# A change to a kernel

A Trainium2 kernel in raw Bass. Each change is traced through the code before it is run; then its result is given, and at the end why.

## The inputs

From the reference program:

~~~python
D_MODEL = 1024
BATCH = 1
SEQ = 256
DEPTH = 1
SB_HEADS = 8
SB_HEAD_DIM = 64
MLA_HEADS = 8
QK_NOPE_DIM = 64
QK_ROPE_DIM = 32
V_HEAD_DIM = 64
Q_LORA_RANK = 256
KV_LORA_RANK = 128
SB_WIDTH = SB_HEADS * SB_HEAD_DIM
MLA_WIDTH = MLA_HEADS * V_HEAD_DIM
D_MIX = SB_WIDTH + MLA_WIDTH
IN_COLS = 3 * SB_WIDTH + Q_LORA_RANK + KV_LORA_RANK + QK_ROPE_DIM
D_FF = 2816
CONV_WIDTH = 3
PLE_DIM = 256
Q_BLOCK = 128
ROPE_THETA = 10000.0
NORM_EPS = 1e-6
MAX_POS_OFFSET = 4096
CHUNK = 64
D_MIX_2 = D_MODEL
C_CONV = D_MIX_2 // 4
CONV_WIDTH_2 = 31
N_HEADS = 8
HEAD_DIM = 64
D_ATT = N_HEADS * HEAD_DIM
D_Q_LAT = 256
D_KV_LAT = 128
IDX_HEADS = 8
IDX_DIM = 64
TOPK_MAX = 256
C_POOL = D_MIX_2 // 4
POOL_WINDOWS = (2, 4, 8, 16)
POOL_GROUP = C_POOL // 4
N_GROUPS = 4
EXPERTS_PER_GROUP = 8
N_EXPERTS = N_GROUPS * EXPERTS_PER_GROUP
D_EXPERT = 512
MOE_BLOCK = 128
EPS = 1e-6
IN_SPLITS = (C_CONV, C_CONV, D_Q_LAT, D_KV_LAT, IDX_HEADS * IDX_DIM, IDX_DIM, IDX_HEADS, C_POOL)
def setup_inputs(seed=0):
    out = dict(first_inputs(seed))
    for name, value in second_inputs(seed + 1).items():
        if name != "x":
            out[name + "_2"] = value
    return out
def setup_inputs(seed=0):
    import zlib
    import numpy as np
    out = dict(_drawn_inputs(seed))
    spreads = {}
    factors = {'conv_b': 6.183,
     'g_ple_gate': 5.526,
     'b_ple_gate': 8.0,
     'norm1_g_2': 8.0,
     'conv_b_2': 52.749,
     'conv_ln_g_2': 8.0,
     'conv_ln_b_2': 50.986,
     'q_norm_g_2': 8.0,
     'kv_norm_g_2': 8.0,
     'w_uq_2': 3.159,
     'w_uk_2': 3.061,
     'pool_scale_2': 5.623,
     'norm2_g_2': 5.33,
     'router_g_b_2': 8.0,
     'router_e_b_2': 8.0}
    for name, (base, spread) in spreads.items():
        noise = np.random.default_rng([zlib.crc32(name.encode()), seed]).standard_normal(out[name].shape)
        drawn = base * np.exp(spread * noise) if base else spread * noise
        out[name] = __import__('jax').numpy.asarray(drawn.astype(out[name].dtype))
    for name, factor in factors.items():
        out[name] = (out[name] * factor).astype(out[name].dtype)
    return out
~~~

## The kernel

This version passes the check below. Parts that the changes do not touch are left out, as marked.

~~~python
import math
import concourse.bass as bass
from concourse import mybir
from contextlib import ExitStack
import numpy as np
F32 = mybir.dt.float32
F32R = mybir.dt.float32r
I32 = mybir.dt.int32
ALU = mybir.AluOpType
ACT = mybir.ActivationFunctionType
AX = mybir.AxisListType
S = 256
# ... lines 13 to 16 left out
BIG = 1e30
GONE = -3.4e38
# ... lines 19 to 37 left out
class Queue:
    def __init__(self, sem, serial=False):
        self.sem, self.count, self.items, self.serial = sem, 0, [], serial
    def __call__(self, fn, *waits, inc=1):
        if self.serial and self.count:
            waits += ((self.sem, self.count),)
        waits = tuple(list(w) if isinstance(w, list) else w for w in waits)
        self.items.append((waits, fn, self.sem if inc else None, 1))
        self.count += 1 if inc else 0
        return (self.sem, self.count)
    def dma(self, fn, sem, value, *waits):
        self.items.append((waits, fn, sem, 16))
        return (sem, value)
    def emit(self, eng):
        seen = {}
        def wait(w):
# ... lines 54 to 59 left out
            sem, v = w
            if v > seen.get(id(sem), 0):
                eng.wait_ge(sem, v)
                seen[id(sem)] = v
        for waits, fn, sem, by in self.items:
# ... lines 65 to 67 left out
            if sem is not None:
                ins.then_inc(sem, by)
def build(nc, A, out):
    with ExitStack() as ctx:
        def sb(name, shape, dt=F32):
            return ctx.enter_context(nc.sbuf_tensor(name, shape, dt))
        def sem(name):
            return ctx.enter_context(nc.semaphore(name))
        ring = sb("ring", [128, RING * SLOT])
        xT = sb("xT", [128, 2048])
# ... lines 78 to 80 left out
        sq = sb("sq", [128, 2048])
        yT = sb("yT", [128, 2048])
        with nc.sbuf_tensor("fr", [128, 17408], F32R) as fr:
            pass
        ar = sb("ar", [128, 17408])
        cols = sb("cols", [128, NCOLS])
        con = sb("con", [128, NCON])
        flag = sb("flag", [128, 1], I32)
        rb = sb("rb", [128, 2, S])
        sd = sb("sd", [128, 2, S])
        misc = sb("misc", [128, 304])
        ps = ctx.enter_context(nc.psum_tensor("ps", [128, 8, 512], F32))
        pe, act, dve = (Queue(sem(f"s_{n}")) for n in ("pe", "act", "dve"))
        pool = Queue(sem("s_pool"), serial=True)
        sp = Queue(None)
        s_ring = [sem(f"s_ring{i}") for i in range(RING)]
        s_out = sem("s_out")
        def load(name, dst, src, *waits):
            return sp.dma(lambda e: e.dma_start(dst, src), sem(f"s_{name}"), 16, *waits)
# ... lines 100 to 105 left out
        def tile(buf, k, o=0):
            return buf[:, o + k * S:o + (k + 1) * S]
        def bank(b, lo=0, hi=512):
            return ps[:, b, lo:hi]
# ... lines 110 to 112 left out
        class Slot:
            def __init__(self, src, n, extra=None):
                if extra is not None:
                    name, places, waits = extra
                    self.i, self.parts, s_, lo = None, [], sem(f"s_{name}"), 0
# ... lines 118 to 130 left out
            def ap(self, lo, n):
                if self.i is None:
                    for a, b, m in self.parts:
                        if a <= lo and lo + n <= b:
                            return m[:, lo - a:lo - a + n]
                return self.mem[:, lo:lo + n]
            def free(self, token):
                if self.i is not None:
                    freed[self.i] = token
        def stream(name, j, n=SLOT, extra=None):
            return Slot(A[name][j][:, 0:n], n, extra)
        read = [None] * 8
# ... lines 143 to 147 left out
        def mm(o, l, r, start, stop, *waits, inc=0):
            return pe(lambda e: e.matmul(o, l, r, start=start, stop=stop, skip_group_check=True), *waits, inc=inc)
        def chain(o, pairs, *waits, first=True):
            n = len(pairs)
            for k, p in enumerate(pairs):
                t = mm(o, p[0], p[1], first and k == 0, k == n - 1, list(waits) if k == 0 else None,
                       p[2] if len(p) > 2 else None, inc=int(k == n - 1))
            return t
        def a_copy(o, i, *w, scale=1.0):
            return act(lambda e: e.activation(o, i, ACT.Copy, scale=scale), *w)
        def a_fn(o, i, f, *w, **kw):
            return act(lambda e: e.activation(o, i, f, **kw), *w)
        def v_copy(o, i, *w):
            return dve(lambda e: e.tensor_copy(o, i), *w)
        def v_tt(o, a, b, op, *w):
            return dve(lambda e: e.tensor_tensor(o, a, b, op), *w)
        def v_ts(o, a, s1, s2, op0, op1, *w):
            if op1 is None:
                return dve(lambda e: e.tensor_scalar(o, a, s1, None, op0), *w)
            return dve(lambda e: e.tensor_scalar(o, a, s1, s2, op0, op1), *w)
        def v_stt(o, a, s, b, op0, op1, *w):
            return dve(lambda e: e.scalar_tensor_tensor(out=o, in0=a, scalar=s, in1=b, op0=op0, op1=op1), *w)
# ... lines 170 to 183 left out
        ident, ntri, ones = cn("ident"), cn("ntri"), cn("ones")
        eps = misc[:, 0:1]
        t_eps = dve(lambda e: e.memset(misc[:, 0:1], EPS))
        def norm_scale(src, nt, dim, which, *waits, at=0, b=None):
            t = a_fn(sq[:, at:at + nt * S], src, ACT.Square, *waits)
# ... lines 189 to 206 left out
        def token_sums(b, squares, which):
            t = group_sums(b, squares, which)
            for j in range(2):
                t2 = mm(ps[:, b, S + j:S + j + 1], sd[:, which, 128 * j:128 * j + 128], ones[:, 0:1], True, True, t, inc=j)
            return t2
        def apply_norm(dst, src, gain, nt, r, t_r, *waits, at=0):
            out_t = []
            for k in range(nt):
                out_t.append(v_stt(tile(dst, k, at), tile(src, k), gain(k), r, ALU.mult, ALU.mult, t_r, d_cols, *waits))
# ... lines 216 to 254 left out
        for name, add, dst in (("sin", 0.0, sinT), ("cos", 0.25, cosT)):
# ... lines 256 to 301 left out
        read[1] = t_rc = v_ts(rcol, ps[:, 1, 0:2], 1.0 / 128, None, ALU.mult, None, t)
# ... lines 303 to 361 left out
        mod = misc[:, 256:304]
        t_mod, part_of = [], {}
# ... lines 364 to 388 left out
        chain(bank(bq, 0, S), tiles_of(w, 0, ncol=448), w.ready, read[bq])
        t1 = chain(bank(bq, S, 512), tiles_of(w, 128, ncol=448))
        chain(bank(bk, 0, S), tiles_of(w, 256, ncol=448), read[bk])
        t2 = chain(ps[R2, bkr, 0:S], tiles_of(w, 384, ncol=448, width=64), read[bkr])
        w.free(t2)
        lat = yT
        read[bq] = t1 = v_tt(by(lat[:, 0:512], S), by(bank(bq), S), wide(rx0, 2), ALU.mult, t1, t_rx)
        read[bk] = tk = v_tt(lat[:, 512:768], bank(bk, 0, S), rx0, ALU.mult, t2)
# ... lines 397 to 400 left out
        read[bkr] = tb
# ... lines 402 to 470 left out
        read[OB[1]] = a_copy(oT[:, 512:1024], bank(OB[1]), pv_done[3])
        t_osb.append(a_fn(ar[:, 512:1024], oT[:, 512:1024], ACT.Square, read[OB[1]]))
        def softmax_heads(score_pair, mask_pair, scale, v, t_vv, bufs, small, fill=None):
# ... lines 474 to 476 left out
            def part1(i):
# ... lines 478 to 483 left out
                t1 = dve(lambda e: e.tensor_reduce(m[:, 0:2], s2[:, :, 0:128], AX.X, ALU.max), t, ptok.get(i - 2))
                t2 = dve(lambda e: e.tensor_reduce(m[:, 2:4], s2[:, :, 128:384], AX.X, ALU.max), t)
# ... lines 486 to 558 left out
        def row_scale(b, nt, at, dim, c, *waits):
            for j in range(2):
                for k in range(nt):
                    o = at + k * S + 128 * j
                    t = mm(ps[:, b, j:j + 1], sq[:, o:o + 128], ones[:, 0:1], j == 0 and k == 0, k == nt - 1, *waits,
                           inc=int(j == 1 and k == nt - 1))
            return row_root(b, dim, c, t)
        def row_root(b, dim, c, t, at=0):
            m = misc[:, c:c + 4]
            read[b] = t = a_fn(m[:, 0:2], ps[:, b, at:at + 2], ACT.Sqrt, t, t_eps, bias=eps, scale=1.0 / dim)
            return m[:, 2:4], dve(lambda e: e.reciprocal(m[:, 2:4], m[:, 0:2]), t)
        def over_rows(b, r, *waits):
            for j in range(2):
                t = mm(bank(b, 128 * j, 128 * j + 128), r[:, j:j + 1].broadcast_to([128, 128]), ident, True, True, *waits, inc=j)
            return t
        part, fac, mt, dg = misc[:, 56:60], misc[:, 72:78], yT, rb[:, 0, :]
        def token_square(j, n, src, *waits):
            i = 2 * j + n
            return a_fn(sq[:, 512 * i:512 * i + 512], src, ACT.Square, *waits, accum_out=part[:, i:i + 1])
        def token_diagonal(j, *waits, beside=None):
            t = v_tt(fac[:, j:j + 1], part[:, 2 * j:2 * j + 1], part[:, 2 * j + 1:2 * j + 2], ALU.add, *waits)
# ... lines 580 to 584 left out
        def leave(j, n, b, t, t_sq, t_mt, t_dg, *waits):
            i = 2 * j + n
            t_sq[j, n] = token_square(j, n, bank(b), t)
            def copy():
                read[b] = t_mt[j, n] = v_copy(mt[:, 512 * i:512 * i + 512], bank(b), t_sq[j, n], *waits)
# ... lines 590 to 627 left out
        XH, XL, FH, FL, WP = 0, 2048, 4096, 9728, 15360
        def split(src, hi, lo, low, *waits):
            t = a_copy(hi, src, *waits)
# ... lines 631 to 640 left out
        t_sq, t_mt, t_dg = {}, {}, {}
# ... lines 642 to 648 left out
        TB = (6, 7, 0, 1)
        tt = [to_features(j, TB, t_dg[j], t_mt[j, 0], t_mt[j, 1]) for j in range(2)]
        t_x = add_turned(TB, lambda k: col("g_post_mix", k), tt)
        sqd = [x_square(i, t_x) for i in range(4)]
# ... lines 653 to 664 left out
        read[3] = th
# ... lines 666 to 668 left out
        def activate(j, bs, t):
            bufs = []
            for half in range(2):
                b, o, yu = bs[half], 1024 * (j % 2) + 512 * half, []
                for i in range(2):
                    f = 2 * j + i + 22 * half
                    y, u = yT[:, o + S * i:o + S * i + S], ps[:, b, S * i:S * i + S]
                    t1 = a_fn(y, u, ACT.Identity, t, conv_prev[j % 2], d_cols, scale=col("conv_w", 88 + f),
                              bias=col("conv_b", f))
                    yu.append((f, y, u, t1))
                t2 = [t1, t1]
# ... lines 680 to 689 left out
            t1 = a_fn(g, g, ACT.Gelu_apprx_tanh, tg_)
            yield
            t1 = p_tt(g, g, v, ALU.mult, t1, tv_)
            yield
            t1 = split(g, fr[:, FH + 512 * j:FH + 512 * j + 512], fr[:, FL + 512 * j:FL + 512 * j + 512], p_tt, t1)
# ... lines 695 to 720 left out
        d_p = sp.dma(lambda e: e.dma_start(ar[:, pT:pT + 512], A["pT"]), sem("s_p"), 16, t_up)
        d_b = sp.dma(lambda e: e.dma_start(ar[:, brow:brow + 1024], A["brow"]), sem("s_b"), 16, t_up)
# ... lines 723 to 730 left out
        t_sq, t_mt, t_dg = {}, {}, {}
# ... lines 732 to 761 left out
        TB = (0, 1, 2, 3)
        tt = [to_features(j, TB, t_dg[j], t_mt[j, 0], t_mt[j, 1]) for j in range(2)]
# ... lines 764 to 768 left out
        sqd = [x_square(i, t_x) for i in range(4)]
        mod_slot(8)
        ZB = {(0, 0): 6, (1, 0): 7, (0, 1): 0, (1, 1): 1}
        t_gz, t_sq, t_dg = {}, {}, {}
# ... lines 773 to 803 left out
        TB = (2, 3, 6, 7)
        tt = [to_features(j, TB, t_dg[j], t_mt[j, 0], t_mt[j, 1]) for j in range(2)]
        t_x = add_turned(TB, lambda k: col("g_post_ple", k), tt)
        sqd = [x_square(i, t_x) for i in range(4)]
# ... lines 808 to 811 left out
        def modulated(part_scale, part_shift, gain):
            gc = misc[:, 64:72]
# ... lines 814 to 826 left out
        ut = ar[:, utri:utri + 128]
        t_ut = p_tt(ut, ones, ntri, ALU.add, t_x)
# ... lines 829 to 839 left out
        read[1] = tg = a_fn(gate, bank(1), ACT.Sigmoid, t, t_x)
        upad = ar[:, up:up + 572].rearrange("p (c t) -> p c t", t=286)
        read[0] = t_u = v_tt(upad[:, :, 30:286], by(bank(0), S), by(gate, S), ALU.mult, tg, t, t_z)
        acc = [ar[:, cacc + S * c:cacc + S * c + S] for c in range(2)]
        t_c = [v_ts(acc[0], upad[:, 0, 0:S], col("conv_k2", 0), col("conv_b2", 0), ALU.mult, ALU.add, t_u, d_cols)]
        for k in range(1, 31):
            t_c[0] = v_stt(acc[0], upad[:, 0, k:k + S], col("conv_k2", k), acc[0], ALU.mult, ALU.add, t_c[0])
        t_c.append(a_fn(acc[1], upad[:, 1, 0:S], ACT.Identity, t_u, d_cols, scale=col("conv_k2", 31), bias=col("conv_b2", 1)))
        t_cp = {}
        def taps(lo, hi):
            for k in range(lo, hi):
                o = ar[:, wT + S * (k % 6):wT + S * (k % 6) + S]
                t = a_fn(o, upad[:, 1, k:k + S], ACT.Copy, t_cp.get(k - 6), scale=col("conv_k2", 31 + k))
# ... lines 853 to 856 left out
        for j in range(2):
            b = 2 + j
            chain(bank(b, 0, S), tiles_of(w, 256 * j), w.ready, read[b])
            t = chain(bank(b, S, 512), tiles_of(w, 256 * j + 128))
            read[b] = a_copy(ar[:, qi + 512 * j:qi + 512 * j + 512], bank(b), t)
            t_qi.append(read[b])
            taps(11 + 8 * j, 19 + 6 * j)
        w.free(t)
        w = stream("win2", 2)
        t = chain(ps[0:72, 4, 0:S], tiles_of(w, 0, width=72), w.ready, read[4])
        ki, wit = ar[:, kiT:kiT + S], ar[64:72, wiT:wiT + S]
        a_copy(ki[0:64, :], ps[0:64, 4, 0:S], t)
        t_wt = a_copy(wit, ps[64:72, 4, 0:S], t, scale=512 ** -0.5)
        read[4] = t_ki = a_copy(ki[64:128, :], ps[0:64, 4, 0:S], t)
        wi = misc[:, 80:96]
        for j in range(2):
            t = mm(ps[:, 5, 8 * j:8 * j + 8], wit[:, 128 * j:128 * j + 128], ident[64:72, 64:72], True, True, t_wt, read[5], inc=j)
        read[5] = t_wi = a_copy(wi, ps[:, 5, 0:16], t)
        t_sc = None
        t_relu = {}
        for i in range(4):
# ... lines 878 to 883 left out
            t = a_fn(as2(rl), two(b), ACT.Relu, t, t_relu.get(i - 2))
            read[b] = read[b + 1] = t
            taps(25 + i, 26 + i)
            for par in range(2):
                h = 2 * i + par
                tn = []
                for lo, hi, c in ((0, 128, 0), (128, 384, 1)):
# ... lines 891 to 893 left out
                    if h == 0:
                        tn.append(v_ts(o, x, s_, 0.0, ALU.mult, ALU.add, t, t_wi))
                    else:
                        tn.append(v_stt(o, x, s_, o, ALU.mult, ALU.add, t, t_sc))
                t_sc = tn
            t_relu[i] = t_sc
# ... lines 900 to 902 left out
        t = dve(lambda e: e.memset(far, OUTSIDE), t_sc)
        wk = ar[:, work:work + 384]
        t = v_copy(wk, sc, t)
        tw = [t, t]
        m8 = misc[:, 96:112]
        def top_rounds(n):
            for _ in range(n):
                for c, (lo, hi) in enumerate(((0, 128), (128, 384))):
                    x, m = wk[:, lo:hi], m8[:, 8 * c:8 * c + 8]
                    tw[c] = dve(lambda e, x=x, m=m: e.max(m, x), tw[c])
                for c, (lo, hi) in enumerate(((0, 128), (128, 384))):
                    x, m = wk[:, lo:hi], m8[:, 8 * c:8 * c + 8]
                    tw[c] = dve(lambda e, x=x, m=m: e.match_replace(x, m, x, GONE), tw[c])
        top_rounds(4)
        for j in range(2):
            t1 = chain(bank(4, S * j, S * j + S), tiles_of(w, 128 + 128 * j), read[4])
        t2 = chain(bank(6, 0, S), tiles_of(w, 384), read[6])
        w.free(t2)
        read[4] = t1 = a_copy(yT[:, 0:512], bank(4), t1)
        tq = a_fn(sq[:, 0:512], yT[:, 0:512], ACT.Square, t1)
        read[6] = tk = a_copy(yT[:, 512:768], bank(6, 0, S), t2)
        tk2 = a_fn(sq[:, 512:768], yT[:, 512:768], ACT.Square, tk)
        w_u = stream("win2", 3, 2048)
        for j in range(2):
            t = chain(bank(7, S * j, S * j + S), tiles_of(w_u, 128 * j, ncol=256), w_u.ready, read[7])
            if j == 0:
                rq, t_rq = row_scale(5, 2, 0, 256, 116, tq, read[5])
                rk_, t_rk = row_scale(0, 1, 512, 128, 120, tk2, read[0])
        w_u.free(t)
        top_rounds(3)
        puv = ar[:, pu:pu + 544].rearrange("p (c t) -> p c t", t=272)
        read[7] = t_pu = a_copy(puv[:, :, 16:272], by(bank(7), S), t, t_z3)
        t = over_rows(5, rq, t_rq, read[5])
        t_cq = []
        for k in range(2):
            t_cq.append(v_stt(tile(ar, k, cqn), tile(yT, k), col("q_norm", k), bank(5, 0, S), ALU.mult, ALU.mult, t, t1))
        read[5] = t_cq[-1]
        t = over_rows(0, rk_, t_rk, read[0])
        read[0] = t_ckv = v_stt(ar[:, ckvn:ckvn + S], yT[:, 512:768], col("kv_norm"), bank(0, 0, S), ALU.mult, ALU.mult, t, tk)
        top_rounds(1)
        ma = ar[:, madd:madd + 384]
        t_ma = v_ts(ma, wk, -3.3e38, -BIG, ALU.is_ge, ALU.mult, tw)
        t_mu = chain(bank(1, 0, S), [(ones, tile(ar, k, cacc)) for k in range(2)], t_c, read[1])
        mu = rb[:, 0, :]
        read[1] = t = a_copy(mu, bank(1, 0, S), t_mu, scale=1.0 / 256)
        cvec = ar[:, cacc:cacc + 512]
        t_d = p_tt(by(cvec, S), by(cvec, S), wide(mu, 2), ALU.subtract, t)
        t_dq = a_fn(sq[:, 768:1280], cvec, ACT.Square, t_d)
# ... lines 951 to 953 left out
        for j in range(2):
            b = 4 if j == 0 else 6
            for n in range(2):
                t = chain(bank(b, n * S, n * S + S),
                          [(w.ap(UQ + k * 512 + 256 * j + 128 * n, 128), tile(ar, k, cqn), t_cq[k]) for k in range(2)], w.ready, read[b])
            read[b] = a_copy(ar[:, qu + 512 * j:qu + 512 * j + 512], bank(b), t)
            t_qu.append(read[b])
        rc, t_rc = row_scale(1, 2, 768, 256, 124, t_dq, read[1])
        for i in range(4):
            b = (7, 5, 4, 6)[i]
            for par in range(2):
                h = 2 * i + par
                t = chain(bank(b, par * S, par * S + S), [(w.ap(UK + 128 * h, 128), tile(ar, i, qu), t_qu[i // 2])], read[b])
            read[b] = a_copy(ar[:, qabs + 512 * i:qabs + 512 * i + 512], bank(b), t)
            t_qa.append(read[b])
        t_vd = []
        for j in range(2):
            b = (7, 5)[j]
            t = chain(bank(b), [(ar[:, ckvn + 128 * j:ckvn + 128 * j + 128], w.ap(UV, 512), t_ckv)], read[b])
            read[b] = a_copy(ar[:, vd + 512 * j:vd + 512 * j + 512], bank(b), t)
            t_vd.append(read[b])
        rw, pw = ar[:, rwo:rwo + 288], ar[:, pwo:pwo + 256]
        pool(lambda e, w=w: e.tensor_copy(rw, w.mem[:, RW:RW + 288]), w.ready)
        t_rw = pool(lambda e, w=w: e.tensor_copy(pw, w.mem[:, RW + 288:RW + 544]), w.ready)
        w.free([t, t_rw])
        t = over_rows(1, rc, t_rc, read[1])
        read[1] = t_dn = v_tt(by(cvec, S), by(cvec, S), wide(bank(1, 0, S), 2), ALU.mult, t, t_d)
        t_mix = []
        for c in range(2):
            t_mix.append(a_fn(tile(yT, c), acc[c], ACT.Silu, t_dn, t_cq, scale=col("ln_g", c), bias=col("ln_b", c)))
        def pview(o, c):
            return ar[:, o:o + 272 * c].rearrange("p (c t) -> p c t", t=272)
        t2 = p_tt(pview(p2, 2)[:, :, 16:272], puv[:, :, 16:272], puv[:, :, 15:271], ALU.add, t_pu)
        t4 = p_tt(pview(p4, 2)[:, :, 16:272], pview(p2, 2)[:, :, 16:272], pview(p2, 2)[:, :, 14:270], ALU.add, t2)
# ... lines 988 to 997 left out
        pmv = by(ar[:, pmx:pmx + 512], S)
        t_pm = p_tt(pmv, pmv, puv[:, :, 16:272], ALU.subtract, tpm)
        gc = misc[:, 48:56]
        t_gc = v_stt(gc, mod[:, 32:40], 1.0, col("norm2_g", 0, 8), ALU.add, ALU.mult, t_mod)
        sh = mod[:, 24:32]
        rwg = ar[:, ctmp:ctmp + 288]
        rw3 = rw.rearrange("p (k n) -> p k n", n=36)
        t_rwg = p_tt(rwg.rearrange("p (k n) -> p k n", n=36), rw3,
                     gc.rearrange("p (k o) -> p k o", o=1).broadcast_to([128, 8, 36]), ALU.mult, t_rw, t_gc, t_u)
        rbias = ar[:, rbo:rbo + 36]
        def dsa_scores(i, b):
            for par in range(2):
                q = qabs + S * (2 * i + par)
                mm(ps[:, b + par, 0:128], ar[:, q:q + 128], ar[:, ckvn:ckvn + 128], True, True,
                   t_qa[i], t_ckv, read[b], read[b + 1])
                t = mm(ps[:, b + par, 128:384], ar[:, q + 128:q + 256], ar[:, ckvn:ckvn + 256], True, True, inc=1)
            return t
        def dsa_mask(i, b, s, t, t_free):
            m2 = ma.rearrange("p (o n) -> p o n", o=1).broadcast_to([128, 2, 384])
            t = v_tt(as2(s), two(b), m2, ALU.add, t, t_free, t_ma)
            read[b] = read[b + 1] = t
            return t
        w_2 = [stream("wout2", j) for j in range(2)]
        mixed, started = [None] * 8, set()
        def wout2(i, ks, last=False):
            b = 4 + i
            for n in range(2):
                for k in ks:
                    t = mm(bank(b, n * S, n * S + S), w_2[i // 2].ap(k * 512 + 256 * (i % 2) + 128 * n, 128), tile(yT, k),
                           b not in started, last and k == ks[-1], w_2[i // 2].ready, mixed[k], read[b],
                           inc=int(n == 1 and k == ks[-1]))
                    started.add(b)
            return t
        def dsa_fill(i):
            if i == 0:
                for k in range(8):
                    t = mm(ps[:, 4, 0:36], sh[:, k:k + 1].broadcast_to([128, 128]), rw3[:, k, :], k == 0, k == 7,
                           t_mod, t_rw, read[4], inc=int(k == 7))
                read[4] = v_tt(rbias, ps[:, 4, 0:36], col("router_b", 0, 36), ALU.add, t, d_cols)
                t_rb.append(read[4])
            elif i == 1:
                for c in range(2):
                    t = chain(bank(5, S * c, S * c + S), [(pw[:, 128 * c:128 * c + 128], tile(ar, c, pmx), t_pm)], t_rw, read[5])
                t_arena.append(t)
                for c in range(2):
                    mixed[c] = t_mix[c]
                    mixed[6 + c] = a_fn(tile(yT, 6 + c), bank(5, S * c, S * c + S), ACT.Copy, t, t_dn, scale=col("pool_scale", c))
                read[5] = mixed[7]
            elif i in (2, 3):
                wout2(0, (0, 1) if i == 2 else (6, 7))
            elif i in (4, 5):
                wout2(1, (0, 1) if i == 4 else (6, 7))
        t_rb, t_arena = [], []
        OB = (6, 7)
        t_at = []
        for j, t in enumerate(softmax_heads(dsa_scores, dsa_mask, 0.125, vd, t_vd,
                              [[pair(o, i) for i in range(2)] for o in (sA, wT)], small, dsa_fill)):
            read[OB[j]] = a_copy(yT[:, 512 + 512 * j:1024 + 512 * j], bank(OB[j]), t, t_ckv)
            mixed[2 + 2 * j] = mixed[3 + 2 * j] = read[OB[j]]
# ... lines 1057 to 1097 stand in the diff
            nonlocal go
            o = ar[:, go:go + 2 * n].rearrange("p (j n) -> p j n", n=n)
            go += 2 * n
            return o
        def rmax(x, *t):
            m = alloc(1)
            return m, dve(lambda e: e.tensor_reduce(m[:, :, 0], x, AX.X, ALU.max), *t)
        def bc(m, n):
            return m.broadcast_to([128, 2, n])
        def first_max(p, n, t):
            m, t = rmax(p, t)
            k = alloc(n)
            t1 = v_tt(k, p, bc(m, n), ALU.is_equal, t)
            rv = cn("rev")[:, 0:n].rearrange("p (o n) -> p o n", o=1).broadcast_to([128, 2, n])
            t1 = v_tt(k, k, rv, ALU.mult, t1)
            m2, t1 = rmax(k, t1)
            return m, k, v_tt(k, k, bc(m2, n), ALU.is_equal, t1), t
        t = [v_stt(lg[:, j, :], ps[:, LG, 36 * j:36 * j + 36], r_h[:, j:j + 1], rbias, ALU.mult, ALU.add, t_lg, t_rh, t_rb, t_arena)
             for j in range(2)]
        read[LG] = t
        gm, goh, t, t_gm = first_max(lg[:, :, 0:4], 4, t)
        dg = alloc(4)
        t_dg = v_tt(dg, lg[:, :, 0:4], bc(gm, 4), ALU.subtract, t_gm)
        t_dg = a_fn(dg, dg, ACT.Exp, t_dg)
        def four(ap):
            return ap.rearrange("p j (g e) -> p j g e", e=8)
# ... lines 1124 to 1151 stand in the diff
            o = base + 256 * (g % 2)
            return ar[:, o:o + 256].rearrange("p (j n) -> p j n", j=2)
        def choose(g):
            t_S[g] = []
            for j in range(2):
                o = choice(S_, g)[:, j, :].rearrange("p (e c) -> p e c", c=32)
                kb = key[:, j, 4 * g:4 * g + 4].rearrange("p (e o) -> p e o", o=1).broadcast_to([128, 4, 32])
# ... lines 1159 to 1183 stand in the diff
                o, x = (choice(base, g)[:, j, :].rearrange("p (e c) -> p e c", c=32) for base in (SG, S_))
# ... lines 1185 to 1191 stand in the diff
        more = {7 + i: (f"more{i}", places, t_arena) for i, places in enumerate(free_at)}
        av, aT, ysb, st = 1536, 2048, 2560, 3584
        sl = aT
        W1, W2_ = bank(0), bank(1)
        t_xg, t_used = {}, {}
        t_sl = t_av = t_aT = t_y = t_st = None
        p_aT = p_w2 = p_cmb = None
        G2ROW, FROW = 5888, 6912
        t_rows = []
        def over_tokens():
            for j in range(2):
                for k in range(8):
                    mm(ps[:, YB[2 * j + k // 4], 128 * (k % 4):128 * (k % 4) + 128], xT[:, k * S + 128 * j:k * S + 128 * j + 128],
                       ident, False, False, tt[k])
        def spread_row(o, c):
            for n in range(2):
                b = 2 + n
                for k in range(4 * n, 4 * n + 4):
                    t = mm(bank(b, 128 * (k % 4), 128 * (k % 4) + 128), c[:, k:k + 1].broadcast_to([128, 128]), ident, True, True,
                           t_mod, read[b], inc=int(k % 4 == 3))
                read[b] = a_copy(ar[:, o + 512 * n:o + 512 * n + 512], bank(b), t)
                t_rows.append(read[b])
        def gather(g, n):
            b = 2 + n
            for c in range(4):
# ... lines 1217 to 1223 stand in the diff
                x = ps[:, b, 128 * c:128 * c + 128]
                if n:
                    t1 = a_fn(o, x, ACT.Identity, t, t_used.get(g - 2), t_gc, scale=gc[:, k:k + 1], bias=sh[:, k:k + 1])
                else:
# ... lines 1228 to 1235 stand in the diff
        for g in range(NE // 4):
            x0 = 1024 * (g % 2)
            if g + 1 < NE // 4:
                choose(g + 1)
                weigh(g + 1)
            for hbk in range(2):
# ... lines 1242 to 1252 stand in the diff
                    t_sl = a_fn(ar[:, sl:sl + 512], W1, ACT.Silu, t, t_av, p_w2)
                    read[0] = t_sl
            t_used[g] = t
            read[1] = t_av = v_tt(ar[:, av:av + 512], ar[:, sl:sl + 512], W2_, ALU.mult, t, t_sl, p_aT)
            if g == 0:
                spread_row(G2ROW, mod[:, 40:48])
            elif g + 1 < NE // 4:
                gather(g + 1, 0)
            for k in range(4):
                t = pe(lambda e, k=k: e.transpose(ps[:, 0, 128 * k:128 * k + 128], ar[:, av + 128 * k:av + 128 * k + 128], ident),
                       t_av, read[0], inc=int(k == 3))
            p_aT = t
            read[0] = t_aT = a_copy(ar[:, aT:aT + 512], bank(0), t, p_w2)
            for j in range(2):
                t = pe(lambda e, j=j, g=g: e.transpose(ps[:, 1, 128 * j:128 * j + 128], choice(SG, g)[:, j, :], ident),
                       t_SG[g], read[1], inc=j)
            t_turned[g] = t
            read[1] = t_st = v_copy(ar[:, st:st + S], bank(1, 0, S), t, p_cmb)
            for k in range(4):
                w = expert_slot(12 * g + 8 + k)
                for n in range(2):
                    for q in range(4):
                        t = mm(ps[32 * q:32 * q + 32, 2 + n, :], ar[:, aT + 128 * k + 32 * q:aT + 128 * k + 32 * q + 32],
                               w.ap(1024 * q + 512 * n, 512), k == 0, k == 3, w.ready, t_aT, read[2 + n],
                               inc=int(n == 1 and q == 3))
                w.free(t)
            p_w2 = t
            ty = []
            for n in range(2):
                o = 512 * n
                read[2 + n] = v_tt(ar[:, ysb + o:ysb + o + 512], bank(2 + n), ar[:, G2ROW + o:G2ROW + o + 512], ALU.mult, t, t_rows, p_cmb)
                ty.append(read[2 + n])
            t_sum = {}
            for n in range(2):
                for j in range(2):
                    t_sum[j, n] = mm(bank(YB[2 * j + n]), ar[:, st + 128 * j:st + 128 * j + 128],
                                     ar[:, ysb + 512 * n:ysb + 512 * n + 512], g == 0, g == NE // 4 - 1, ty[n], t_st,
                                     read[YB[2 * j + n]] if g == 0 else None, inc=1)
            p_cmb = t_sum[1, 1]
            if g == 0:
                gather(1, 0)
            if g + 1 < NE // 4:
                gather(g + 1, 1)
            if g == 1:
                over_tokens()
            if g == 2:
                spread_row(FROW, col("final_g", 0, 8))
        main = (pe, act, dve, pool, sp)
        others = [Queue(sem(f"o_{n}")) for n in ("pe", "act", "dve")]
        o_ring = [sem(f"o_ring{i}") for i in range(RING)]
        def overflow(pe, act, dve, sp):
            uses, freed, turn = [0] * RING, [None] * RING, [0]
            def slot(j):
                i = turn[0] % RING
                turn[0] += 1
                uses[i] += 1
                dst = ring[:, i * SLOT:(i + 1) * SLOT]
                return i, sp.dma(lambda e: e.dma_start(dst, A["exps"][j]), o_ring[i], 16 * uses[i], freed[i])
            def omm(o, l, r, start, stop, *waits, inc=0):
# ... lines 1312 to 1315 left out
            for i, b in enumerate(YB):
                t_kept = act(lambda e, i=i, b=b: e.activation(ar[:, kept + 512 * i:kept + 512 * i + 512], bank(b), ACT.Copy))
            t = dve(lambda e: e.scalar_tensor_tensor(out=G, in0=key, scalar=32.0, in1=G, op0=ALU.is_ge, op1=ALU.mult))
            for j in range(2):
                t2 = pe(lambda e, j=j: e.transpose(ps[0:32, 0, 128 * j:128 * j + 128], G[:, j, :], ident), t, inc=j)
            gTt = ar[0:32, gT:gT + S]
            t_gT = act(lambda e: e.activation(gTt, ps[0:32, 0, 0:S], ACT.Copy), t2)
            rd[0] = t_gT
            for n in range(4):
                for c in range(4):
                    y = yT[:, 512 * n + 128 * c:512 * n + 128 * c + 128]
                    t = pe(lambda e, n=n, c=c, y=y: e.transpose(ps[:, n, 128 * c:128 * c + 128], y, ident),
                           rd[0] if n == 0 else None, inc=int(c == 3))
                for c in range(4):
                    k = 4 * (n % 2) + c
                    o, x = hT[:, k * S + 128 * (n // 2):k * S + 128 * (n // 2) + 128], ps[:, n, 128 * c:128 * c + 128]
                    t_gT = rd[n] = act(lambda e, o=o, x=x, k=k: e.activation(o, x, ACT.Identity, scale=gc[:, k:k + 1],
                                                                          bias=sh[:, k:k + 1]), t)
            t_gr, t_gb, t_a2, t_sl = [None] * 2, [None] * 2, [None] * 2, [None] * 2
            for ex in range(NE):
# ... lines 1336 to 1340 left out
                t_gr[p] = t = omm(bank(3, 0, S), ones[0:32, :], gr, True, True, t, rd[3], inc=1)
                rd[3] = t_gbc = act(lambda e, gb=gb: e.activation(gb, bank(3, 0, S), ACT.Copy), t, t_gb[p])
                acts = []
                hs = []
                for hbk in range(2):
                    for s_ in range(4):
                        i, rdy = slot(12 * (ex // 4) + 4 * hbk + s_)
                        for m in range(4):
                            for kk_ in range(2):
                                k = 2 * s_ + kk_
                                o = i * SLOT + 1024 * q + 512 * kk_ + 128 * m
                                t = omm(ps[:, m // 2, (m % 2) * S:(m % 2) * S + S] if hbk == 0 else
                                        ps[:, 2 if m < 2 else 3, (m % 2) * S:(m % 2) * S + S],
                                        ring[:, o:o + 128], tile(hT, k), k == 0 and m % 2 == 0, k == 7,
                                        rdy, rd[m // 2 + 2 * hbk], t_gbc, inc=int(m == 3 and kk_ == 1))
                        freed[i] = t
                    hs.append(t)
                for m in range(4):
# ... lines 1359 to 1361 left out
                    t1 = act(lambda e, s2=s2, m=m, c=c: e.activation(s2, ps[:, m // 2, c:c + S], ACT.Silu), hs, t_sl[0])
                    rd[m // 2] = t1
                    t1 = dve(lambda e, s2=s2, a_=a_, m=m, c=c: e.tensor_tensor(a_, s2, ps[:, 2 + m // 2, c:c + S], ALU.mult), t1, t_a2[p])
                    rd[2 + m // 2] = t1
                    acts.append(dve(lambda e, a_=a_, gb=gb: e.tensor_tensor(a_, a_, gb, ALU.mult), t1))
# ... lines 1367 to 1377 left out
            for m in range(8):
                o, y, g2 = tile(xT, m), ps[:, YB[m // 2], (m % 2) * S:(m % 2) * S + S], mod[:, 40 + m:41 + m]
                t = dve(lambda e, o=o, y=y, g2=g2: e.tensor_scalar(o, y, g2, None, ALU.mult), t)
            for j in range(2):
                for n in range(2):
                    b = YB[2 * j + n]
                    omm(bank(b), ident, ar[:, kept + 1024 * j + 512 * n:kept + 1024 * j + 512 * n + 512], True, False, t, t_kept)
                    for c in range(4):
                        o = (4 * n + c) * S + 128 * j
                        t2 = omm(bank(b, 128 * c, 128 * c + 128), xT[:, o:o + 128], ident, False, True, inc=int(c == 3))
            return t2
        ends = [(q.sem, q.count) for q in (pe, act, dve, pool)]
# ... lines 1390 to 1392 left out
        def branch(mine, over):
            def run(e):
                e.wait_ge(*t_flag)
                reg = e.alloc_register()
                e.reg_load(reg, flag[0:1, 0:1])
                with e.If_ne(reg, 0):
                    for s_, n in ends:
                        e.wait_ge(s_, n)
                    over.emit(e)
                    e.wait_ge(*t_end)
            mine.items.append(((), run, None, 0))
        for mine, over in ((pe, o_pe), (act, o_act), (dve, o_dve), (sp, o_sp)):
            branch(mine, over)
        part, whole = misc[:, 116:120], misc[:, 120:126]
        act(lambda e: e.preload_act_table_set("sqrt_and_others"), inc=0)
        t_sq = {}
        for n in range(2):
            for j in range(2):
                i = 2 * j + n
                t_sq[j, n] = a_fn(hT[:, 512 * i:512 * i + 512], bank(YB[i]), ACT.Square, t_sum[j, n], accum_out=part[:, i:i + 1])
        for j in range(2):
            t = v_tt(whole[:, j:j + 1], part[:, 2 * j:2 * j + 1], part[:, 2 * j + 1:2 * j + 2], ALU.add, t_sq[j, 0], t_sq[j, 1])
            t = a_fn(whole[:, 2 + j:3 + j], whole[:, j:j + 1], ACT.Sqrt, t, t_eps, bias=eps, scale=1.0 / 1024)
            r = whole[:, 4 + j:5 + j]
            t = dve(lambda e, j=j, r=r: e.reciprocal(r, whole[:, 2 + j:3 + j]), t)
            for n in range(2):
                o = 1024 * j + 512 * n
                t = v_stt(yT[:, o:o + 512], bank(YB[2 * j + n]), r, ar[:, FROW + 512 * n:FROW + 512 * n + 512], ALU.mult, ALU.mult,
                          t, t_rows)
            sp.dma(lambda e, j=j: e.dma_start(out[:, 1024 * j:1024 * j + 1024], yT[:, 1024 * j:1024 * j + 1024]), s_out, 16, t)
# ... lines 1423 to 1446 left out
def _slots(parts):
    out = np.zeros((len(parts), 128, SLOT), np.float32)
    for i, w in enumerate(parts):
# ... lines 1450 to 1452 left out
def lay_out(I):
# ... lines 1454 to 1458 left out
    A["xT"] = _feat(L["x"][0])
    A["pT"] = _feat(L["p"][0, 0])
    A["brow"] = np.ascontiguousarray(np.broadcast_to(L["b_ple_gate"].reshape(1, 1024), (128, 1024)))
    A["pos"] = np.ascontiguousarray(np.broadcast_to(L["positions"].astype(np.int32).reshape(1, S), (128, S)))
# ... lines 1463 to 1549 left out
~~~

## The check

Each version is built for the chip and then run in the instruction-level simulator with its race detector on. The run must end, and the outputs must be finite and agree with the reference within bounds. A version can fail by a data race, a semaphore race, a deadlock, NaN or inf, wrong values, a read of memory that it has not written, or a refusal by the build. The simulator fills memory that was never written with NaN and refuses most reads of bytes that still belong to an earlier tile. The race detector takes semaphore waits and drains, with what follows from them, as order. Queue order serves between TensorE's matmuls and transposes, except in the row-tile case below; on another engine it does not order a compute instruction's write after an earlier compute instruction's read, whatever the distance. It also counts as data races, when nothing orders them, two engines on one PSUM bank and 32-partition quadrant, reads included; two matmuls from different row tiles of one tiling mode into one bank and quadrant; and two Pool instructions in which different Q7 cores both read or both write the same 16 partitions, the cores being counted from each operand's start partition. A wait on an engine's compute instruction covers its earlier compute instructions. Most reads of SBUF or PSUM bytes last written under another tensor's name are refused, padding included.

## Change 1, to the kernel above

~~~diff
--- before.py
+++ after.py
@@ -1057,41 +1057,56 @@
             t_at.append(read[OB[j]])
         t_arena += [t, t_at, t_c, t_pm, t_pu, t_d, t_rwg, t_rb]
         LG, ST = 0, 1
-        tt, t_lg, sqd = [], None, []
-        def tile_sums(i):
-            for n in range(2):
-                k = 2 * i + n
-                for j in range(2):
-                    o = k * S + 128 * j
-                    mm(ps[:, LG, 36 * j:36 * j + 36], xT[:, o:o + 128], rwg[:, 36 * k:36 * k + 36], k == 0 and j == 0, k == 7,
-                       tt[k], t_rwg, read[LG])
-                for j in range(2):
-                    o = k * S + 128 * j
-                    t = mm(ps[:, ST, j:j + 1], sq[:, o:o + 128], ones[:, 0:1], k == 0 and j == 0, k == 7, sqd[i], read[ST],
-                           inc=int(n == 1 and j == 1))
+        tt, t_lg, t_sq = [], None, {}
+        act(lambda e: e.preload_act_table_set("sqrt_and_others"), inc=0)
+        def tile_logits(k):
+            for j in range(2):
+                o = k * S + 128 * j
+                t = mm(ps[:, LG, 36 * j:36 * j + 36], xT[:, o:o + 128], rwg[:, 36 * k:36 * k + 36], k == 0 and j == 0, k == 7,
+                       tt[k], t_rwg, read[LG], inc=j)
             return t
-        for i in range(4):
-            t = wout2(i, (2, 3, 4, 5) if i < 2 else (0, 1, 6, 7, 2, 3, 4, 5), last=True)
-            w_2[i // 2].free(t)
+        def tile_squares(k):
+            q = 32 * (k % 4)
+            return mm(ps[q:q + 32, ST, 0:S], ones[:, 0:32], tile(sq, k), k < 4, k >= 4, t_sq[k], read[ST], inc=1)
+        def wout2_tile(k, ks):
+            i, n = k // 2, k % 2
             b = 4 + i
-            for n in range(2):
-                k = 2 * i + n
-                tt.append(v_stt(tile(xT, k), bank(b, n * S, n * S + S), mod[:, 16 + k:17 + k], tile(xT, k), ALU.mult, ALU.add, t, t_mod))
+            for kk_ in ks:
+                t = mm(bank(b, n * S, n * S + S), w_2[i // 2].ap(kk_ * 512 + 256 * (i % 2) + 128 * n, 128), tile(yT, kk_),
+                       b not in started, kk_ == ks[-1], w_2[i // 2].ready, mixed[kk_], read[b], inc=int(kk_ == ks[-1]))
+                started.add(b)
+            x = tile(xT, k)
+            tt.append(v_stt(x, bank(b, n * S, n * S + S), mod[:, 16 + k:17 + k], x, ALU.mult, ALU.add, t, t_mod))
             read[b] = tt[-1]
-            sqd.append(a_fn(sq[:, i * 512:(i + 1) * 512], xT[:, i * 512:(i + 1) * 512], ACT.Square, tt[-1], t_rc))
-            if i:
-                t_lg = tile_sums(i - 1)
-        t_lg = tile_sums(3)
-        r_h, t_rh = row_root(ST, 1024, 112, t_lg)
-        t_h2 = []
-        for n, b in enumerate((2, 3, 4, 5)):
+            t_sq[k] = a_fn(tile(sq, k), x, ACT.Square, tt[-1], t_rc)
+            return t
+        for k in range(8):
+            t = wout2_tile(k, (2, 3, 4, 5) if k < 4 else (0, 1, 6, 7, 2, 3, 4, 5))
+            if k == 3 or k == 7:
+                w_2[k // 4].free(t)
+            for p in {3: (0, 1), 5: (2, 3), 6: (4, 5), 7: (6, 7)}.get(k, ()):
+                t_lg = tile_logits(p)
+                t_st = tile_squares(p)
+        sums = ar[:, 768:1024]
+        t_st = a_copy(sums, bank(ST, 0, S), t_st, t_arena)
+        def token_major(n):
+            b = 2 + n
             for c in range(4):
                 k = 4 * (n % 2) + c
                 x = xT[:, k * S + 128 * (n // 2):k * S + 128 * (n // 2) + 128]
                 t = pe(lambda e, b=b, c=c, x=x: e.transpose(ps[:, b, 128 * c:128 * c + 128], x, ident), read[b], tt[k],
                        inc=int(c == 3))
-            read[b] = a_fn(yT[:, 512 * n:512 * n + 512], bank(b), ACT.Copy, t, t_rh, t_lg, scale=r_h[:, n // 2:n // 2 + 1])
-            t_h2.append(read[b])
+            return t
+        t_tr = {0: token_major(0)}
+        for j in range(2):
+            t = mm(ps[:, ST, S + j:S + j + 1], sums[:, 128 * j:128 * j + 128], ones[:, 0:1], True, True, t_st, inc=j)
+        r_h, t_rh = row_root(ST, 32 * 1024, 112, t, S)
+        t_h2 = {}
+        for n in (0, 2, 1, 3):
+            if n:
+                t_tr[n] = token_major(n)
+            read[2 + n] = t_h2[n] = a_fn(yT[:, 512 * n:512 * n + 512], bank(2 + n), ACT.Copy, t_tr[n], t_rh, t_lg,
+                                         scale=r_h[:, n // 2:n // 2 + 1])
         go = 80
         lg = ar[:, 0:72].rearrange("p (j n) -> p j n", n=36)
         def alloc(n):
@@ -1124,28 +1139,23 @@
         def over(ap):
             return ap.rearrange("p j (o e) -> p j o e", o=1).broadcast_to([128, 2, 4, 8])
         gex = goh.rearrange("p j (g o) -> p j g o", o=1).broadcast_to([128, 2, 4, 8])
-        pick, el = alloc(32), alloc(8)
-        t = v_tt(four(pick), four(lg[:, :, 4:36]), gex, ALU.mult, t)
-        t = dve(lambda e: e.tensor_reduce(el, pick.rearrange("p j (g e) -> p j e g", e=8), AX.X, ALU.add), t)
-        m1, oh1, t, t_m1 = first_max(el, 8, t)
-        rest = alloc(8)
-        t = v_stt(rest, oh1, -BIG, el, ALU.mult, ALU.add, t)
-        m2, oh2, t, t_m2 = first_max(rest, 8, t)
-        msk = alloc(8)
-        t_oh2 = t
-        t = v_tt(msk, oh1, oh2, ALU.add, t)
-        M = alloc(32)
-        tM = v_tt(four(M), gex, over(msk), ALU.mult, t)
-        key = alloc(32)
+        away, masked, top, few, left, M, key = alloc(4), alloc(32), alloc(8), alloc(8), alloc(32), alloc(32), alloc(32)
+        t_few = dve(lambda e: e.memset(few, 3.0e38), t_arena)
+        t = v_ts(away, goh, BIG, BIG, ALU.mult, ALU.subtract, t)
+        t_mk = v_tt(four(masked), four(lg[:, :, 4:36]), away.rearrange("p j (g o) -> p j g o", o=1).broadcast_to([128, 2, 4, 8]),
+                    ALU.add, t)
+        t = [dve(lambda e, j=j: e.max(top[:, j, :], masked[:, j, :]), t_mk) for j in range(2)]
+        t_top = v_copy(few[:, :, 0:2], top[:, :, 0:2], t, t_few)
+        t = [dve(lambda e, j=j: e.match_replace(left[:, j, :], few[:, j, :], masked[:, j, :], GONE), t_top) for j in range(2)]
+        tM = v_ts(M, left, -3.3e38, None, ALU.is_le, None, t)
         t_k1 = v_ts(key, M, -1000.0, 1000.0, ALU.mult, ALU.add, tM)
         rk = 1
-        m0, m1_ = M[:, 0, :], M[:, 1, :]
-        chain(ps[:, rk, 0:32], [(ut, m0)], tM, t_ut, read[rk])
-        t_rk0 = chain(ps[:, rk, 32:64], [(ones, m0), (ut, m1_)])
-        t_rk = chain(ps[:, rk, 64:96], [(ones, m0), (ones, m1_)])
+        m0, m1_, both = M[:, 0, :], M[:, 1, :], M.rearrange("p j n -> p (j n)")
+        mm(ps[:, rk, 0:64], ut, both, True, False, tM, t_ut, read[rk])
+        t_rk0 = mm(ps[:, rk, 32:64], ones, m0, False, True, inc=1)
         S_, SG = 512, 1024
         key2 = key.rearrange("p j n -> p (j n)")
-        t_key = v_tt(key2, key2, ps[:, rk, 0:64], ALU.add, t_k1, t_rk)
+        t_key = v_tt(key2, key2, ps[:, rk, 0:64], ALU.add, t_k1, t_rk0)
         iota = cn("iota").rearrange("p (o c) -> p o c", o=1)
         t_S, t_SG, t_taken, t_turned = {}, {}, {}, {}
         def choice(base, g):
@@ -1159,25 +1169,10 @@
                 t_S[g].append(v_tt(o, kb, iota.broadcast_to([128, 4, 32]), ALU.is_equal, t_key, t_taken.get(g - 2),
                                    t_SG.get(g - 2)))
         choose(0)
-        gs = alloc(1)
-        t1 = dve(lambda e: e.tensor_reduce(gs[:, :, 0], dg, AX.X, ALU.add), t_dg)
-        de = alloc(1)
-        t2 = v_tt(de, m2, m1, ALU.subtract, t_m1, t_m2)
-        t2 = a_fn(de, de, ACT.Exp, t2)
-        den = alloc(1)
-        t1 = v_stt(den, de, 1.0, gs, ALU.add, ALU.mult, t1, t2)
-        t1 = dve(lambda e: e.reciprocal(den, den), t1)
-        v_tt(oh2, oh2, bc(de, 8), ALU.mult, t2, t_oh2, t)
-        gat = alloc(8)
-        t2 = v_tt(gat, oh1, oh2, ALU.add, (dve.sem, dve.count))
-        t2 = v_tt(gat, gat, bc(den, 8), ALU.mult, t1, t2)
-        G = alloc(32)
-        tG = v_tt(four(G), gex, over(gat), ALU.mult, t2)
+        share, gs, denom, G = alloc(32), alloc(1), alloc(1), left
         assert go <= 512
-        mxc = alloc(1)
-        t = dve(lambda e: e.tensor_reduce(mxc[:, 0, :], ps[:, rk, 64:96], AX.X, ALU.max), t_rk)
-        read[rk] = t
-        t_flag = v_ts(flag[:, :], mxc[:, 0, :], 32.0, None, ALU.is_gt, None, t)
+        t1 = v_tt(share, masked, bc(top[:, :, 0:1], 32), ALU.subtract, t_top)
+        t_sh = a_fn(share, share, ACT.Exp, t1)
         def weigh(g):
             t_SG[g] = []
             for j in range(2):
@@ -1185,7 +1180,6 @@
                 gb = G[:, j, 4 * g:4 * g + 4].rearrange("p (e o) -> p e o", o=1).broadcast_to([128, 4, 32])
                 t_SG[g].append(pool(lambda e, o=o, x=x, gb=gb: e.tensor_tensor(o, x, gb, ALU.mult), tG, t_S[g],
                                     t_turned.get(g - 2)))
-        weigh(0)
         YB = (4, 5, 6, 7)
         free_at = [[ar[:, 3840 + SLOT * i:3840 + SLOT * (i + 1)]] for i in range(3)]
         free_at.append([hT[:, :], ar[:, 16128:17152], rb.rearrange("p a t -> p (a t)"), sd.rearrange("p a t -> p (a t)")])
@@ -1217,7 +1211,7 @@
                 k = 4 * n + c
                 t = chain(ps[:, b, 128 * c:128 * c + 128],
                           [(yT[:, 1024 * j + 128 * k:1024 * j + 128 * k + 128], choice(S_, g)[:, j, :]) for j in range(2)],
-                          t_S[g], t_h2, read[b])
+                          t_S[g], list(t_h2.values()), read[b])
             for c in range(4):
                 k = 4 * n + c
                 o = sq[:, 1024 * (g % 2) + 128 * k:1024 * (g % 2) + 128 * k + 128]
@@ -1228,8 +1222,35 @@
                     t1 = v_ts(o, x, gc[:, k:k + 1], sh[:, k:k + 1], ALU.mult, ALU.add, t, t_used.get(g - 2), t_gc)
             read[b] = t1
             t_xg[g, n], t_taken[g] = t1, t
-        gather(0, 0)
-        gather(0, 1)
+        def first_gather(p):
+            tk = []
+            for k in (2 * p, 2 * p + 1):
+                b, c = 2 + k % 2, 128 * (k // 2)
+                for j in range(2):
+                    t = mm(bank(b, c, c + 128), yT[:, 1024 * j + 128 * k:1024 * j + 128 * k + 128], choice(S_, 0)[:, j, :],
+                           j == 0, j == 1, t_S[0][j], t_h2[2 * j + k // 4], read[b], inc=j)
+                o = sq[:, 128 * k:128 * k + 128]
+                if k % 2:
+                    t1 = a_fn(o, bank(b, c, c + 128), ACT.Identity, t, t_gc, scale=gc[:, k:k + 1], bias=sh[:, k:k + 1])
+                else:
+                    t1 = v_ts(o, bank(b, c, c + 128), gc[:, k:k + 1], sh[:, k:k + 1], ALU.mult, ALU.add, t, t_gc)
+                tk.append(t1)
+            t_taken[0] = t
+            return tk
+        t_first = {0: first_gather(0)}
+        mm(ps[:, rk, 64:96], ones, m0, False, False)
+        t_rk = mm(ps[:, rk, 64:96], ones, m1_, False, True, inc=1)
+        mxc = misc[:, 80:81]
+        t = dve(lambda e: e.tensor_reduce(mxc, ps[:, rk, 64:96], AX.X, ALU.max), t_rk, t_sc)
+        read[rk] = t
+        t_flag = v_ts(flag[:, :], mxc, 32.0, None, ALU.is_gt, None, t)
+        t1 = dve(lambda e: e.tensor_reduce(gs[:, :, 0], dg, AX.X, ALU.add), t_dg)
+        t = v_tt(share, share, M, ALU.mult, t_sh, tM)
+        t2 = dve(lambda e: e.tensor_reduce(denom[:, :, 0], share, AX.X, ALU.add), t)
+        t2 = v_tt(denom, denom, gs, ALU.mult, t1, t2)
+        t2 = dve(lambda e: e.reciprocal(denom, denom), t2)
+        tG = v_tt(G, share, bc(denom, 32), ALU.mult, t, t2)
+        weigh(0)
         placed = {j: stream("exps", j, extra=more.get(j)) for j in (0, 1, 2, 3, 4, 7, 8, 9, 10, 5, 6)}
         def expert_slot(j):
             return placed[j] if j in placed else stream("exps", j)
@@ -1242,11 +1263,16 @@
                 for s_ in range(4):
                     j = 12 * g + 4 * hbk + s_
                     w = expert_slot(j)
+                    for p in {1: (1, 2), 2: (3,)}.get(j, ()):
+                        t_first[p] = first_gather(p)
+                        if p == 3:
+                            read[2], read[3] = t_first[3]
                     for kk_ in range(2):
                         k = 2 * s_ + kk_
                         for q in range(4):
                             t = mm(ps[32 * q:32 * q + 32, hbk, :], sq[:, x0 + 128 * k + 32 * q:x0 + 128 * k + 32 * q + 32],
-                                   w.ap(1024 * q + 512 * kk_, 512), k == 0, k == 7, w.ready, t_xg[g, k // 4], read[hbk],
+                                   w.ap(1024 * q + 512 * kk_, 512), k == 0, k == 7, w.ready,
+                                   t_xg[g, k // 4] if g else t_first[k // 2], read[hbk],
                                    inc=int(kk_ == 1 and q == 3))
                     w.free(t)
                 if hbk == 0:
~~~

### Trace

1. Hunks in diff order.
- Hunk 1: the `wout2` tail becomes per-tile `wout2_tile(k)`, with matmuls into one half of bank `4 + k//2`, a VectorE `v_stt` and a ScalarE Square per tile. New are `tile_logits` (bank LG=0), `tile_squares` (bank ST=1, column quadrants), `sums = ar[:, 768:1024]`, `token_major` (banks 2..5), and `row_root` at column S with dim 32·1024. `t_h2` becomes a dict.
- Hunk 2: expert top-2 through `max` and `match_replace`, with new allocations in `ar` below 512. The rank matmuls go into bank rk=1, columns 0:64.
- Hunk 3: the gate arithmetic is removed, and `share`, `gs`, `denom`, `G = left` come in.
- Hunk 4: `weigh(0)` moves later.
- Hunk 5: `gather` waits on `list(t_h2.values())`.
- Hunk 6: `first_gather(p)` on banks 2 and 3, count matmuls into bank 1 columns 64:96, `mxc = misc[:, 80:81]`, and the flag and gate sums.
- Hunk 7: `first_gather(1..3)` is issued inside the expert loop, and the g=0 matmuls wait on `t_first`.

2. `wout2_tile`, k=0. i=0, n=0, b=4. The matmuls for kk_ = 2, 3, 4, 5 write `bank(4, 0, 256)`, which covers all 128 partitions. Only the last one increments the PE semaphore, and its token is `t`. VectorE then runs `v_stt(x, bank(b, n * S, n * S + S), ..., t, t_mod)`, which reads bank 4 columns 0:256. The next line is `read[b] = tt[-1]`, so `read[4]` is now `tt[0]`. `b not in started` is false here because `dsa_fill` started bank 4 at i=2, so these matmuls accumulate.

3. k=1. i=0, n=1, b=4 again, output `bank(4, 256, 512)`. Can TensorE write bank 4 while VectorE reads its other half? The PSUM page of the Trainium skill states that disjoint columns of one bank and quadrant still collide. The matmul's waits are `w_2[i // 2].ready, mixed[kk_], read[b]`, and `read[4]` is evaluated after step 2's assignment, so it is `tt[0]`. The first matmul of tile 1 therefore waits for the VectorE read, which closes the suspicion. The same holds for the pairs (2,3), (4,5) and (6,7) on banks 5, 6 and 7. The k=1 matmuls do not set start, so the partial sums from `dsa_fill` survive. For k=4, bank 6 is not yet started: the first matmul clears the bank's bits, and k=5 overwrites on its first matmul and then adds.

4. `tile_logits` and `tile_squares`. The schedule runs p=0,1 after k=3, p=2,3 after k=5, p=4,5 after k=6, and p=6,7 after k=7. After k=6, `tt` has 7 entries, so `tt[4]` and `tt[5]` exist. In `tile_squares`, q = 0, 32, 64, 96 with start set for p<4. Each start clears only its own quadrant of bank 1, and p=4..7 accumulate onto them. Each quadrant holds 32 equal rows, so summing all 128 partitions of `sums` gives 32 times the total. `row_root(ST, 32 * 1024, ...)` divides that out. All four are column tiles of one row tile, which is legal.

5. Bank 1 after the sums. `a_copy(sums, bank(ST, 0, S), t_st, t_arena)` reads bank 1, and the two column matmuls wait on the new `t_st`. `row_root` reads `ps[:, 1, 256:258]` after `t` and sets `read[1]`. The rank matmul waits on `read[rk]`, and this chain is ordered. `sums` lies in 768:1024, which is the g=1 half of `S_`. `choose(1)` waits on `t_key`, which waits on `t_rk0`, a TensorE instruction issued after the matmuls that read `sums`, so that overwrite is covered.

6. Routing values. `away` is goh·BIG − BIG, giving 0 or −1e30. `few` holds the top two values and six entries of 3e38 that match nothing. `M` marks entries at or below −3.3e38, and only GONE = −3.4e38 qualifies. For other groups `share` is exp(−1e30) = 0, which is finite. Allocation from 80 adds roughly 2·(4+32+8+8+32+32+32) = 296 plus `share` 64, some small fields and the first_max parts, and stays under 512.

7. Bank 1, the new order. `t_key = v_tt(key2, key2, ps[:, rk, 0:64], ALU.add, t_k1, t_rk0)` is a VectorE read of bank 1. Previously it waited on `t_rk`, which came after every write to the bank. The writes `mm(ps[:, rk, 64:96], ones, m0, False, False)` now come later and carry no waits of their own. Is TensorE ordered after `t_key` by then? `first_gather(0)` is issued before them, and its matmuls wait on `t_S[0][j]`. Those VectorE instructions come after `t_key` and wait on it, so PE's wait covers the read. The bits of columns 64:96 were cleared by the start on columns 0:64, so the first matmul overwrites and the second adds. This closes.

8. `first_gather(0)`. k=0: b=2, c=0, and VectorE reads bank 2 columns 0:128 after `t`. k=1: b=3, c=0, and ScalarE reads bank 3 columns 0:128. The matmul waits are `t_S[0][j], t_h2[2 * j + k // 4], read[b]`. The function never assigns `read[b]`, so `read[2]` stays `t_h2[0]` and `read[3]` stays `t_h2[1]`. The `sq` writes follow `t`, which comes after the `tile_squares` reads on TensorE.

9. Expert loop, g=0, j=0. The matmuls for k=0,1 wait on `t_first[k // 2]` = `t_first[0]`, which holds both readers from step 8. PE has therefore seen the p=0 reads of banks 2 and 3 finish. These matmuls also wait on `read[0]`.

10. j=1: `{1: (1, 2), 2: (3,)}` issues p=1 and p=2 back to back. For p=1, k=2 writes bank 2 columns 128:256, which is safe by step 9, and VectorE's `v_ts` reads it after `t`. k=3 writes bank 3 columns 128:256, and ScalarE reads it. For p=2, k=4 gives b=2, c=256, and its matmuls wait on `t_S[0][j]`, `t_h2[1]` or `t_h2[3]`, and the stale `read[2]`. Does any of these cover the k=2 `v_ts`? `t_S[0]` is a VectorE token issued well before it, and `t_h2` is a ScalarE token issued before all gathers. The wait on `t_first[1]` arrives only with the expert matmuls for k=2,3, which are queued after p=2. TensorE thus writes bank 2 columns 256:384 while VectorE may be reading bank 2 columns 128:256 on all four quadrants, with nothing ordering the two. k=5 does the same on bank 3 against ScalarE's k=3 read.

11. j=2, p=3. k=6 writes bank 2 columns 384:512 and k=7 writes bank 3. By then PE has waited on `t_first[1]` only. The k=4 and k=5 reads belong to `t_first[2]`, whose wait comes after p=3. This is a second unordered pair on both banks.

12. The rest. `mxc = misc[:, 80:81]` reuses `wi`, and its writer waits on `t_sc`, the last readers. `G = left` is written after `t`, which waits on `tM`, the reader of `left`. `read[2], read[3] = t_first[3]` orders the later `spread_row`. Lines of `gather` and `weigh` that are left out are not judged.

13. Weighing. Steps 2 to 9 close on printed waits. The first fault is in step 10: the k=4 matmul into bank 2 is unordered with VectorE's read for k=2, and bank 3 has the matching fault with ScalarE. The missing order holds on every schedule, since no semaphore links the pair. Step 11 repeats it. No earlier refusal or wrong value was found, so the forecast is a PSUM bank data race.

Verdict before the run: it fails with a data race (chance of passing: 4 in 100).

### Result

The version failed with a data race.

~~~text
PsumBankConflict: PSUM bank conflict (core 0): DVE READ(ps) and the earlier PE WRITE(ps) both use PSUM bank 2, partitions 0-31, and nothing orders them: the earlier instruction is PE instruction #2212 and engine DVE is only synchronized with PE instructions through #2208.
Prior Instruction I-3701 :  PE Matmult out=[dt.float32@ps_set+1280:[[4096, 128], [1, 128]]] in=[dt.float32@ar_set+640:[[17408, 128], [1, 128]], dt.float32@yT_set+1536:[[2048, 128], [1, 128]]] start_tensor_calc=False stop_tensor_calc=True tile_size=(128, 128) tile_position=(0, 0)  update:S[s_pe]++1
Current Instruction I-9687 : DVE TensorScalarPtr wait:S[s_pe]>=427 out=[dt.float32@sq_set+256:[[2048, 128], [1, 128]]] in=[dt.float32@ps_set+1152:[[4096, 128], [1, 128]], dt.float32@misc_set+50:[[304, 128], [1, 1]], dt.float32@misc_set+282:[[304, 128], [1, 1]]] op0=AluOpType.mult reverse0=False op1=AluOpType.add reverse1=False apply_transpose=False is_tensor_scalar_addr=False is_scalar_tensor_tensor=False is_tensor_tensor_scan=False negate_second_output=False  update:S[s_dve]++1
~~~

## Trying a fix

Step 10 found this. PE #2212 writes `ps` element 1280, bank 2 column 256, for k=4, j=1. The DVE read at 1152, column 128, is k=2's `v_ts`, synchronized only through its own #2208. `first_gather` must update `read[b]`, also covering bank 3 and step 11.

~~~diff
--- before.py
+++ after.py
@@ -1235,4 +1235,5 @@
                 else:
                     t1 = v_ts(o, bank(b, c, c + 128), gc[:, k:k + 1], sh[:, k:k + 1], ALU.mult, ALU.add, t, t_gc)
+                read[b] = t1
                 tk.append(t1)
             t_taken[0] = t
~~~

Each later gather now waits on the VectorE reader of bank 2 or the ScalarE reader of bank 3 before its first matmul. Those readers wait only for earlier TensorE work and `t_gc`, so no cycle of waits appears. The first gather still waits on the token-major reads. No storage or increment is added. The remaining risk is a later race or a wrong value in the new routing that this early stop concealed. Chance of passing: 86 in 100.

The patched version passed the check.

The run confirms that `read[b] = t1` closes the reported pair and that no other fault shows in this check; the patched version was not run on a chip. The patch cures the fault. It gives up overlap between one gather's matmuls and the previous gather's reads of the same bank. Queueing p=2 and p=3 after the expert matmuls of j=1 and j=2 looks like another place, not run.

## Why change 1 failed

The deciding rule stands in the message and in the Trainium skill, "PSUM — Partial Sum Buffer": two engines on one bank and quadrant collide even at disjoint columns, giving status 1004 and wrong reads. On a chip the result can be wrong whenever the two accesses overlap in time. Before the change, `gather` ran its reads after all four chains of the bank and then set `read[b] = t1`, so the bank's next writer waited.

The trace in hindsight. Step 10 decided it: it found that `read[2]` stays stale and that the wait on `t_first[1]` is queued after p=2. One remark in step 12 is wrong: no line of `gather` or `weigh` is left out, since each stands in the kernel or in the diff.

The bank 3 twin in step 10 and the p=3 pair in step 11 were never reported, since the run stopped first. In the patched version `read[b]` orders both. The code of steps 2 to 7 and the reuse of `mxc` and `left` in step 12 are unchanged there and pass the simulator.

The allocation bound in step 6 holds on printed lines: 80 + 12 for `first_max` + 8 for `dg` + 296 + 64 for `share` + 4 for `gs` and `denom` gives 464, under 512.

To carry over. When a loop that filled a PSUM bank and then evacuated it is split into pieces that share the bank by columns, check that each later piece's matmuls are ordered after the earlier piece's reader, by their own wait or by one queued before them on TensorE, or that they use another bank or other quadrants. Follow the order in which the pieces are queued on TensorE, since a wait that comes after the next piece's matmuls does not cover them.
